# A change to a kernel

A Trainium2 kernel in Tile for eight cores. Each change is traced through the code before it is run; then its result is given, and at the end why.

## The inputs

From the reference program:

~~~python
D_MODEL = 1024
BATCH = 1
SEQ = 512
DEPTH = 1
NSA_HEADS = 8
NSA_KV_HEADS = 2
NSA_GROUP = NSA_HEADS // NSA_KV_HEADS
NSA_HEAD_DIM = 128
CMP_BLOCK = 32
CMP_STRIDE = 16
CMP_HIDDEN = 256
SEL_BLOCK = 64
SEL_TOPK = 16
WINDOW = 512
NSA_Q_BLOCK = 64
MLA_HEADS = 8
MLA_Q_RANK = 384
MLA_KV_RANK = 256
MLA_NOPE_DIM = 128
MLA_ROPE_DIM = 64
MLA_QK_DIM = MLA_NOPE_DIM + MLA_ROPE_DIM
MLA_V_DIM = 128
MLA_Q_BLOCK = 128
D_FF = 2816
CONV_WIDTH = 3
ROPE_THETA = 10000.0
NORM_EPS = 1e-6
NEG_INF = -1e30
SEL_FORCE = 1e9
W_NSA_Q = NSA_HEADS * NSA_HEAD_DIM
W_NSA_KV = NSA_KV_HEADS * NSA_HEAD_DIM
IN_SPLITS = (W_NSA_Q,
             W_NSA_KV, W_NSA_KV,
             W_NSA_KV, W_NSA_KV,
             W_NSA_KV, W_NSA_KV,
             3 * NSA_HEADS,
             MLA_Q_RANK, MLA_KV_RANK,
             MLA_ROPE_DIM,
             2 * D_MODEL)
IN_WIDTH = sum(IN_SPLITS)
IN_OFFSETS = tuple(int(v) for v in np.cumsum(IN_SPLITS)[:-1])
~~~

The reference program's inputs, by name, type and shape, before any split over the cores:

~~~text
x: bfloat16 [1, 512, 1024]
c: bfloat16 [1, 1024]
w_ada: bfloat16 [1, 1024, 6144]
b_ada: bfloat16 [1, 6144]
attn_norm: bfloat16 [1, 1024]
ffn_norm: bfloat16 [1, 1024]
w_in: bfloat16 [1, 1024, 5336]
nsa_q_norm: bfloat16 [1, 128]
nsa_kc_norm: bfloat16 [1, 128]
nsa_ks_norm: bfloat16 [1, 128]
nsa_kw_norm: bfloat16 [1, 128]
cmp_k_pe: bfloat16 [1, 32, 128]
cmp_k_w1: bfloat16 [1, 4096, 256]
cmp_k_w2: bfloat16 [1, 256, 128]
cmp_v_pe: bfloat16 [1, 32, 128]
cmp_v_w1: bfloat16 [1, 4096, 256]
cmp_v_w2: bfloat16 [1, 256, 128]
mla_cq_norm: bfloat16 [1, 384]
mla_ckv_norm: bfloat16 [1, 256]
w_uq: bfloat16 [1, 384, 1536]
w_ukv: bfloat16 [1, 256, 2048]
mla_q_norm: bfloat16 [1, 192]
mla_k_norm: bfloat16 [1, 192]
w_o: bfloat16 [1, 1024, 1024]
w_up: bfloat16 [1, 1024, 5632]
w_conv: bfloat16 [1, 3, 5632]
b_conv: bfloat16 [1, 5632]
w_down: bfloat16 [1, 2816, 1024]
~~~

## The kernel

This version passes the check below. Parts that the changes do not touch are left out, as marked.

~~~python
import numpy as np
import ml_dtypes
from concourse import bass, mybir
from concourse.kernels.custom_comms.mesh import tile_mesh_einops_device
BF = mybir.dt.bfloat16
F32 = mybir.dt.float32
HF = mybir.dt.float16
A = mybir.AluOpType
AF = mybir.ActivationFunctionType
AX = mybir.AxisListType
G = [list(range(8))]
EPS = 1e-6
NEG = -1e30
ds = bass.ds
def input_shard_spec():
    r = ("core_a", "core_b", "hbm")
    return {
        "c": (None, r),
        "w_ada": (None, r, None),
        "cmp_k_w1": (None, r, None),
        "cmp_v_w1": (None, r, None),
        "cmp_k_pe": (None, r, None),
        "cmp_v_pe": (None, r, None),
    }
def _consts():
# ... lines 26 to 42 left out
    for r in range(8):
        m = 1.0 if r < 4 else 0.0
        cc[r] = np.array([m, 1.0 - m, 1.0 / 384 if r < 4 else 1.0 / 256, -m], np.float32)
    ms = np.zeros((8, 2, 128), np.float16)
    for r in range(8):
        ms[r, 0 if r < 4 else 1] = 1.0
    return cb, ch, cs, cc, ms
def kernel(tc, ins, outs):
    nc = tc.nc
    V, S, P, T, Y = nc.vector, nc.scalar, nc.gpsimd, nc.tensor, nc.sync
# ... lines 53 to 63 left out
    def gather(dst, src, pat, stream=None):
        tile_mesh_einops_device(tc, dst, src, repeat=pat, replica_groups=G, stream=stream)
    def exchange(dst, src, pat, stream=None):
        tile_mesh_einops_device(tc, dst, src, rearrange=pat, replica_groups=G, stream=stream)
    with tc.sbuf_pool(name="sb", bufs=1) as sb, tc.sbuf_pool(name="wk", bufs=4) as wk, \
            tc.psum_pool(name="ps", bufs=2) as ps:
        def st(shape, dt, name, tag=None):
            return sb.tile(shape, dt, name=name, tag=tag or name)
        def wf(shape, dt=F32):
            return wk.tile(shape, dt, name="wf", tag="wf", bufs=2)
        def wb(shape, dt=HF):
            return wk.tile(shape, dt, name="wb", tag="wb", bufs=12)
        def tiny(n):
            return wk.tile([128, n], F32, name="tiny", tag="tiny", bufs=12)
        def sc4():
            return ps.tile([128, 512], F32, name="sc4", tag="sc4", bufs=4)
        def pt(shape, dt=HF):
            return ps.tile(shape, dt, name="pt", tag="pt")
        def po():
            return ps.tile([128, 512], F32, name="po", tag="po")
# ... lines 84 to 95 left out
        VT = st([77, 128], BF, "VT")
# ... lines 97 to 104 left out
        def load_gain(nm):
            n = ins[nm].shape[1]
            Y.dma_start(out=gr[:, goff[nm]:goff[nm] + n], in_=ins[nm][0:1, :])
# ... lines 108 to 138 left out
        def load_mid():
            V.tensor_copy(w1[0:1, 0, 0, 0:1], kvs[0:1, 0, 0, 0, 0:1])
            for kd, nm in enumerate(("cmp_k_w1", "cmp_v_w1")):
                Y.dma_start(out=w1[:, kd], in_=ins[nm][0].rearrange("(l p) n -> p l n", p=128))
            Y.dma_start(out=wukv[:], in_=ins["w_ukv"][0].rearrange("(a p) n -> p a n", p=128)[:, :, ds(pid * 256, 256)])
            Y.dma_start(out=wuq[:], in_=ins["w_uq"][0].rearrange("(a p) n -> p a n", p=128)[:, :, ds(pid * 192, 192)])
# ... lines 145 to 158 left out
        def load_late():
            for h in range(8):
                Y.dma_start(out=wadB[:, 512 * h:512 * h + 512], in_=ins["w_ada"][0][:, 2048 + 512 * h:2560 + 512 * h])
# ... lines 162 to 178 left out
        def filler(n, gate, w=512):
            fp = po()
            for _ in range(n):
                T.matmul(fp[:, 0:w], lhsT=gate, rhs=dum[:, 0:w], start=True, stop=True)
        def rsqrt(dst, ss, inv, n=1):
            V.tensor_scalar(dst, ss, inv, EPS, op0=A.mult, op1=A.add)
            P.tensor_tensor(dst, dst, nhalf[0:dst.shape[0], 0:n], op=A.pow)
        E = mybir.EngineType
        manual = tc.manual_schedule(engines={E.PE, E.DVE, E.Activation, E.SP})
        manual.__enter__()
        sc_t = st([128, 1], F32, "sc_t")
        S.activation(sc_t[:], cT[:], AF.Tanh, scale=0.5)
# ... lines 191 to 194 left out
        def mod_cols(wada, n, dst):
            mp = po()
            for i in range(n):
                T.matmul(mp[:, i:i + 1], lhsT=wada[:, i * 128:(i + 1) * 128], rhs=sc[:], start=True, stop=True)
            V.tensor_copy(dst, mp[:, 0:n])
# ... lines 200 to 212 left out
        for hf in range(2):
# ... lines 214 to 216 left out
            if hf == 0:
                V.tensor_copy(xT[:, 0:4, :], xt_ps[:])
            else:
                S.copy(xT[:, 4:8, :], xt_ps[:])
        xsrc = st([128, 4, 128], HF, "xsrc")
# ... lines 222 to 245 left out
        def rope64(out, x, cos, sin):
            n = x.shape[1]
            r1 = wb([128, n, 2, 64])
            r2 = wb([128, n, 2, 64])
            xm = x.rearrange("p n h d -> p (n h) d")
            V.tensor_tensor(r1[:].rearrange("p n h d -> p (n h) d"), xm, cos, op=A.mult)
            V.tensor_tensor(r2[:].rearrange("p n h d -> p (n h) d"), xm, sin, op=A.mult)
            V.tensor_tensor(out[:, :, 0, :], r1[:, :, 0, :], r2[:, :, 1, :], op=A.subtract)
            V.tensor_tensor(out[:, :, 1, :], r1[:, :, 1, :], r2[:, :, 0, :], op=A.add)
        def h4(t_):
            return t_.rearrange("p n (h d) -> p n h d", h=2)
# ... lines 257 to 268 left out
        GS = st([128, 128], HF, "GS")
# ... lines 270 to 304 left out
        def hmod(k):
            src = hTa[:, 4 * (k // 4):4 * (k // 4) + 4, k % 4, :]
            if k not in (2, 4, 6):
                V.tensor_scalar(hM[:, k], src, Aa[:, k:k + 1], Ba[:, k:k + 1], op0=A.mult, op1=A.add)
            else:
                S.activation(hM[:, k], src, AF.Identity, scale=Aa[:, k:k + 1], bias=Ba[:, k:k + 1])
        lss = st([128, 2], F32, "lss")
# ... lines 312 to 324 left out
        def q_mm(tp):
            qa = sc4()
            for u in range(2):
                for i, k in enumerate(korder):
                    T.matmul(qa[:, 131 * u:131 * u + 131], lhsT=hM[:, k, 2 * tp + u, :], rhs=wq[:, k, 0:131], start=(i == 0), stop=(i == 7))
            qpss[tp] = qa
        def bg_mm(tp):
            bg_ps = sc4()
            for u in range(2):
                for k in range(8):
                    T.matmul(bg_ps[:, 256 * u:256 * u + 256], lhsT=hM[:, k, 2 * tp + u, :], rhs=wqb[:, k, :], start=(k == 0), stop=(k == 7))
            S.activation(th[:, 2 * tp:2 * tp + 2, :], bg_ps[:].rearrange("p (a b) -> p a b", a=2), AF.Tanh, scale=0.5)
# ... lines 337 to 361 left out
        def q_tr(tp, qb):
            ts = slice(2 * tp, 2 * tp + 2)
            qt_ps = pt([128, 2, 128])
            for u in range(2):
                T.transpose(qt_ps[:, u, :], qb[:, u, :], identh)
            V.tensor_copy(qT[:, ts, :], qt_ps[:])
# ... lines 368 to 402 left out
        GK = st([128, 128], HF, "GK")
# ... lines 404 to 422 left out
        def u_scores(t, b):
            Sp = sc4()
            n = 128 * t
            if b < 2:
                ops = [(qT[:, t, :], kvR[:, 4 * b:4 * b + 4, 0, :])]
            else:
                ops = [(mN[:, 0, t, :], mN[:, 1]), (mR[:, 0, t, :], mR[:, 1])]
            last = len(ops) - 1
            if t > 0:
                for i, (l_, r_) in enumerate(ops):
                    T.matmul(Sp[:, 0:n], lhsT=l_, rhs=r_[:, 0:t, :], start=(i == 0), stop=(i == last))
            T.matmul(Sp[:, n:n + 128], lhsT=ident, rhs=mneg, start=True, stop=False)
            for i, (l_, r_) in enumerate(ops):
                T.matmul(Sp[:, n:n + 128], lhsT=l_, rhs=r_[:, t, :], start=False, stop=(i == last))
            state[t, b] = Sp
        def u_exp(t, b):
            n = 128 * (t + 1)
            Sp = state[t, b]
            V.tensor_reduce(nmx[:, t, b:b + 1], Sp[:, 0:n], axis=AX.X, op=A.max, negate=True)
            Pb = wk.tile([128, 512], HF, name="Pb", tag="Pb", bufs=4)
            S.activation(Pb[:, 0:n], Sp[:, 0:n], AF.Exp, scale=1.0, bias=nmx[:, t, b:b + 1],
                         accum_out=sums[:, t, b:b + 1])
            state[t, b] = Pb
        def u_scale(t, b):
            n = 128 * (t + 1)
            Pb = state[t, b]
            mul = tg3[:, t, 1 + b:2 + b] if b < 2 else 2.0
            V.reciprocal(sums[:, t, b:b + 1], sums[:, t, b:b + 1])
            V.tensor_scalar(Pb[:, 0:n], Pb[:, 0:n], sums[:, t, b:b + 1], mul, op0=A.mult, op1=A.mult)
        def u_tr(t, b):
            Pb = state[t, b]
            tp = pt([128, 4, 128])
            for i in range(t + 1):
                T.transpose(tp[:, i, :], Pb[:, i * 128:(i + 1) * 128], identh)
            PT = st([128, t + 1, 128], HF, "PT%d%d" % (t, b))
            if b == 1:
                S.copy(PT[:], tp[:, 0:t + 1, :])
            else:
                V.tensor_copy(PT[:], tp[:, 0:t + 1, :])
            state[t, b] = PT
        osrc = st([128, 2, 4, 2, 128], HF, "osrc")
        nosync = mybir.DependencyInfo(mybir.DependencyClass.NoSync, mybir.DependencyReason.DATA)
        def u_pv(t):
            O = po()
            for b in range(2):
                for i in range(t + 1):
                    T.matmul(O[:, 0:128], lhsT=state[t, b][:, i, :], rhs=kvR[:, 4 * b + i, 1, :], start=(b == 0 and i == 0), stop=False)
            last = T.matmul(O[:, 0:128], lhsT=PcT[:, t, :], rhs=vcc[:], start=False, stop=True)
            for i in range(t + 1):
                m_ = T.matmul(O[:, 128:256], lhsT=state[t, 2][:, i, :], rhs=mV[:, i, :], start=(i == 0), stop=(i == t))
                if i == 0:
                    tc.add_manual_dep(m_.ins, last.ins.name, nosync, reason="one open group per bank")
            ab = wb([128, 256])
            V.scalar_tensor_tensor(ab[:], th[:, t, :], 1.0, O[:, 0:256], op0=A.add, op1=A.mult)
            state[t, 3] = ab
        def u_out(t):
            ab = state[t, 3]
            ot = po()
            T.matmul(ot[:, 0:128], lhsT=ab[:, 0:128], rhs=identh, start=True, stop=False)
            T.matmul(ot[:, 0:128], lhsT=ab[:, 128:256], rhs=identh, start=False, stop=True)
            S.activation(osrc[:, t // 2, :, t % 2, :], ot[:, 0:128].unsqueeze(1).to_broadcast([128, 4, 128]), AF.Copy, scale=0.25)
# ... lines 484 to 504 left out
        def m_sq(tp):
            ts = slice(2 * tp, 2 * tp + 2)
            mq_, mk_, mvp = mst[tp]
            for i, src in ((1, mk_), (0, mq_)):
                for u in range(2):
                    S.activation(junk[:, 0:192], src[:, u, :], AF.Square, accum_out=mss[:, 2 * tp + u, i:i + 1])
            V.tensor_scalar(mss[:, ts, 1], mss[:, ts, 1], 1.0 / 192, EPS, op0=A.mult, op1=A.add)
            V.tensor_scalar(mss[:, ts, 0], mss[:, ts, 0], 192.0 * EPS, None, op0=A.add)
            m2 = mss[:, ts, :].rearrange("p a b -> p (a b)")
            P.tensor_tensor(m2, m2, nhalf[:, 0:4], op=A.pow)
            S.copy(mV[:, ts, :], mvp[:, 0:256].rearrange("p (a b) -> p a b", a=2))
        def m_ev(tp):
            ts = slice(2 * tp, 2 * tp + 2)
            mq_, mk_, mvp = mst[tp]
            mb = wk.tile([128, 2, 384], HF, name="mb", tag="mb", bufs=2)
            mx = wb([128, 2, 2, 64])
            for u in range(2):
                t = 2 * tp + u
                V.scalar_tensor_tensor(mx[:, u, 1, :], mk_[:, u, 128:192], mss[:, t, 1:2], gb[:, 576:640], op0=A.mult, op1=A.mult)
                V.scalar_tensor_tensor(mx[:, u, 0, :], mq_[:, u, 128:192], mss[:, t, 0:1], gb[:, 384:448], op0=A.mult, op1=A.mult)
            r1 = wb([128, 2, 4, 32])
            r2 = wb([128, 2, 4, 32])
            cos = cs[:, ts, 128:160].unsqueeze(2).to_broadcast([128, 2, 4, 32])
            sin = cs[:, ts, 160:192].unsqueeze(2).to_broadcast([128, 2, 4, 32])
            xm = mx[:].rearrange("p u i (h d) -> p u (i h) d", h=2)
            V.tensor_tensor(r1[:], xm, cos, op=A.mult)
            V.tensor_tensor(r2[:], xm, sin, op=A.mult)
            r1v = r1[:].rearrange("p u (i h) d -> p u i h d", h=2)
            r2v = r2[:].rearrange("p u (i h) d -> p u i h d", h=2)
            ov = mb[:, :, 256:384].rearrange("p u (i h d) -> p u i h d", i=2, h=2)
            V.tensor_tensor(ov[:, :, :, 0, :], r1v[:, :, :, 0, :], r2v[:, :, :, 1, :], op=A.subtract)
            V.tensor_tensor(ov[:, :, :, 1, :], r1v[:, :, :, 1, :], r2v[:, :, :, 0, :], op=A.add)
            for u in range(2):
                t = 2 * tp + u
                V.scalar_tensor_tensor(mb[:, u, 128:256], mk_[:, u, 0:128], mss[:, t, 1:2], GK[:], op0=A.mult, op1=A.mult)
            V.tensor_tensor(mb[:, :, 0:128], mq_[:, :, 0:128], mss[:, ts, 0:1].to_broadcast([128, 2, 128]), op=A.mult)
            mst[tp] = mb
        def m_tr(tp):
            ts = slice(2 * tp, 2 * tp + 2)
            mb = mst[tp]
            mt = pt([128, 2, 4, 128])
            for u in range(2):
                T.transpose(mt[:, u, 0, :], mb[:, u, 0:128], identh)
                T.transpose(mt[:, u, 1, :], mb[:, u, 128:256], identh)
                T.transpose(mt[0:64, u, 2, :], mb[:, u, 256:320], identh)
                T.transpose(mt[0:64, u, 3, :], mb[:, u, 320:384], identh)
            (V.tensor_copy if tp == 0 else S.copy)(mN[:, :, ts, :].rearrange("p a b c -> p b a c"), mt[:, :, 0:2, :])
            (V.tensor_copy if tp == 0 else S.copy)(mR[:, :, ts, :].rearrange("p a b c -> p b a c"), mt[0:64, :, 2:4, :])
        hid = st([128, 4, 31], HF, "hid")
        kcs = st([31, 1], F32, "kcs")
# ... lines 555 to 565 left out
            zpe = st([128, 4], F32, "zpe")
            V.tensor_copy(zpe[:], zp[:, 124:128])
            z = st([128, 4, 31], F32, "z")
            V.tensor_tensor(z[:], zp[:, 0:124].rearrange("p (a b) -> p a b", a=4), zpe[:].unsqueeze(2).to_broadcast([128, 4, 31]), op=A.add)
            zt = st([128, 4, 31], F32, "zt")
            S.activation(zt[:], z[:], AF.Tanh, scale=0.5)
            cst["z"] = (z, zt)
        def c_2():
            z, zt = cst["z"]
            V.tensor_scalar(zt[:], zt[:], 0.5, 0.5, op0=A.mult, op1=A.add)
            V.tensor_tensor(hid[:], zt[:], z[:], op=A.mult)
            kc_ps = po()
            for kd in range(2):
                for hf in range(2):
                    T.matmul(kc_ps[0:31, kd * 128:(kd + 1) * 128], lhsT=hid[:, kd * 2 + hf, :], rhs=w2[:, kd, hf, :],
                             start=(hf == 0), stop=(hf == 1))
            S.activation(junk[0:31, 0:128], kc_ps[0:31, 0:128], AF.Square, accum_out=kcs[:])
            S.copy(vcc[:], kc_ps[0:31, 128:256])
            cst["kc"] = kc_ps
        def c_3():
            kc_ps = cst["kc"]
            rsqrt(kcs[:], kcs[:], 1.0 / 128)
            kcb = st([31, 128], HF, "kcb")
            V.scalar_tensor_tensor(kcb[:], kc_ps[0:31, 0:128], kcs[:], gb[0:31, 128:256], op0=A.mult, op1=A.mult)
            cst["kcb"] = kcb
        def c_4():
            kct_ps = pt([128, 31])
            T.transpose(kct_ps[:, 0:31], cst["kcb"][:], identh[0:31, 0:31])
            V.tensor_copy(kcT[:], kct_ps[:, 0:31])
        Pc = st([128, 4, 31], HF, "Pc")
        cnm = st([128, 4], F32, "cnm")
        def c_5a(h):
            Sc = po()
            for t in (2 * h, 2 * h + 1):
                T.matmul(Sc[:, t * 31:(t + 1) * 31], lhsT=ident, rhs=cmask[:, t * 31:(t + 1) * 31], start=True, stop=False)
                T.matmul(Sc[:, t * 31:(t + 1) * 31], lhsT=qT[:, t, :], rhs=kcT[:], start=False, stop=True)
            cst["sc", h] = Sc
        def c_5b(h):
            Sc = cst["sc", h]
            ts = slice(2 * h, 2 * h + 2)
            V.tensor_reduce(cnm[:, ts], Sc[:, 62 * h:62 * h + 62].rearrange("p (t n) -> p t n", t=2), axis=AX.X, op=A.max, negate=True)
            V.tensor_scalar(cnm[:, ts], cnm[:, ts], 1e29, None, op0=A.min)
            for t in (2 * h, 2 * h + 1):
                S.activation(Pc[:, t, :], Sc[:, t * 31:(t + 1) * 31], AF.Exp, scale=1.0, bias=cnm[:, t:t + 1],
                             accum_out=sums[:, t, 3:4])
        cfc = st([128, 4], F32, "cfc")
        def c_6a(h):
            ts = slice(2 * h, 2 * h + 2)
            V.tensor_scalar(cfc[:, ts], sums[:, ts, 3], 1e-30, None, op0=A.max)
            V.reciprocal(cfc[:, ts], cfc[:, ts])
            V.tensor_tensor(cfc[:, ts], tg3[:, ts, 0], cfc[:, ts], op=A.mult)
            V.tensor_tensor(Pc[:, ts], Pc[:, ts], cfc[:, ts].unsqueeze(2).to_broadcast([128, 2, 31]), op=A.mult)
        def c_6b(h):
            ts = slice(2 * h, 2 * h + 2)
            pct = pt([128, 2, 128])
            for t in range(2):
                T.transpose(pct[0:31, t, :], Pc[:, 2 * h + t, :], identh)
            V.tensor_copy(PcT[:, ts], pct[0:31])
        mpart2 = st([128, 32], F32, "mpart2")
        mall2 = st([128, 8, 32], F32, "mall2")
        def mod2_a():
            mod_cols(wadB, 32, mpart2[:])
            gather(mall2[:], mpart2[:], "R p f -> S p R f", stream="mod")
        wo = st([128, 8, 256], BF, "wo")
        Afo = st([128, 2], F32, "Afo")
        gaA = st([128, 2], F32, "gaA")
        Bfh = st([128, 8], HF, "Bfh")
        gAF = st([128, 512], F32, "gAF")
        dg = st([128, 4, 128], HF, "dg", "xn")
        AxT = st([128, 2, 2, 128], F32, "AxT")
        def mod2_b():
            msum2 = st([128, 32], F32, "msum2")
            V.tensor_reduce(msum2[:], mall2[:].rearrange("p r c -> p c r"), axis=AX.X, op=A.add)
            V.tensor_tensor(msum2[:], msum2[:], vc[:, 16:48], op=A.add)
            Af = st([128, 8], F32, "Af")
            V.scalar_tensor_tensor(Af[:], msum2[:, 16:24], 1.0, vc[:, 56:64], op0=A.add, op1=A.mult)
            V.tensor_copy(Afo[:], Af[:, ds(q4 * 2, 2)])
            V.tensor_copy(Bfh[:], msum2[:, 8:16])
            gc = st([128, 2, 2], F32, "gc")
            V.tensor_copy(gc[:, 0, :], msum2[:, ds(q4 * 2, 2)])
            V.tensor_copy(gc[:, 1, :], msum2[:, ds(q4 * 2 + 24, 2)])
            V.tensor_tensor(gaA[:], gc[:, 0, :], Afo[:], op=A.mult)
            for i in range(4):
                S.activation(dg[:, i, :], identh, AF.Copy, scale=gc[:, i // 2, i % 2:i % 2 + 1])
        def mod2_c():
            gp = po()
            T.matmul(gp[:], lhsT=ones[:], rhs=dg[:], start=True, stop=True)
            S.copy(gAF[:], gp[:])
        def mod2_d():
            xqt = pt([128, 2, 2, 128], BF)
            for h in range(2):
                for f in range(2):
                    T.transpose(xqt[:, h, f, :], xq[:, h, 128 * f:128 * f + 128], ident)
            for f in range(2):
                S.activation(AxT[:, :, f, :], xqt[:, :, f, :], AF.Copy, scale=Afo[:, f:f + 1])
        WT = st([128, 3, 8], F32, "WT")
        WTh = st([128, 3, 4], F32, "WTh")
        WS = st([128, 3, 2], F32, "WS")
        D = st([128, 3, 2, 3, 128], HF, "D")
        yb = st([128, 3, 2, 514], HF, "yb")
        def conv_w():
            cw = pt([128, 3, 8], BF)
            for a in range(3):
                n = 128 if a < 2 else 96
                T.transpose(cw[0:n, a, 0:8], W4[:, a * 128:a * 128 + n], ident[0:8, 0:8])
            for n, sl in ((128, slice(0, 2)), (96, slice(2, 3))):
                V.tensor_copy(WT[0:n, sl, :], cw[0:n, sl, :])
                V.tensor_scalar(WTh[0:n, sl, 0:3], WT[0:n, sl, 0:3], 0.5, None, op0=A.mult)
                V.tensor_reduce(WS[0:n, sl, :], WT[0:n, sl, 0:6].rearrange("p a (v t) -> p a v t", v=2), axis=AX.X, op=A.add)
        def conv_d(a):
            n = 128 if a < 2 else 96
            for vg in range(2):
                for tp in range(3):
                    if (vg * 3 + tp) % 3 == 2:
                        P.tensor_scalar(D[0:n, a, vg, tp, 0:n], identh[0:n, 0:n], WT[0:n, a, vg * 3 + tp:vg * 3 + tp + 1], None,
                                        op0=A.mult)
                    else:
                        S.activation(D[0:n, a, vg, tp, 0:n], identh[0:n, 0:n], AF.Copy, scale=WT[0:n, a, vg * 3 + tp:vg * 3 + tp + 1])
        wup = st([128, 8, 2, 352], BF, "wup", "W12")
        wd = [st([128, 4, 3, 256], BF, "wd%d" % h, tg_) for h, tg_ in enumerate(("L6", "La6"))]
        def load_wo():
            V.tensor_copy(wo[0:1, 0, 0:1], latA[0:1, 0, 0, 0:1])
            wov = ins["w_o"][0].rearrange("(k p) n -> p k n", p=128)
            for h in range(2):
                Y.dma_start(out=wo[:, 4 * h:4 * h + 4], in_=wov[:, 4 * h:4 * h + 4, ds(q4 * 256, 256)])
        def load_ffn():
            V.tensor_copy(wup[0:1, 0, 0, 0:1], zA[0:1, 0, 0:1])
            wupv = ins["w_up"][0].rearrange("(k p) n -> p k n", p=128)
            for h in range(4):
                ks = slice(2 * h, 2 * h + 2)
                Y.dma_start(out=wup[:, ks, 0], in_=wupv[:, ks, ds(pid * 352, 352)])
                Y.dma_start(out=wup[:, ks, 1], in_=wupv[:, ks, ds(pid * 352 + 2816, 352)])
            wdv = ins["w_down"][0].rearrange("(r f) n -> f r n", r=8)
            for h, w_ in enumerate(wd):
                P.memset(w_[96:128, :, 2, :], 0.0)
                for a in range(3):
                    n = 128 if a < 2 else 96
                    Y.dma_start(out=w_[0:n, :, a, :], in_=wdv[128 * a:128 * a + n, 4 * h:4 * h + 4, ds(q4 * 256, 256)])
        bp = st([128, 3, 2], F32, "bp")
        cbias = st([128, 3, 2], F32, "cbias")
        cbh = st([128, 3, 2], F32, "cbh")
        def bprime():
            bp_ps = po()
            for a in range(3):
                n = 128 if a < 2 else 96
                for vg in range(2):
                    c0 = 2 * a + vg
                    for k in range(8):
                        T.matmul(bp_ps[0:n, c0:c0 + 1], lhsT=wup[:, k, vg, a * 128:a * 128 + n], rhs=Bfh[:, k:k + 1],
                                 start=(k == 0), stop=(k == 7))
            bpf = bp_ps[:, 0:6].rearrange("p (a v) -> p a v", a=3)
            for n, asl in ((128, slice(0, 2)), (96, slice(2, 3))):
                V.tensor_copy(bp[0:n, asl], bpf[0:n, asl])
                V.tensor_scalar(yb[0:n, asl, :, 0:2], bp[0:n, asl].unsqueeze(3).to_broadcast([n, asl.stop - asl.start, 2, 2]),
                                -1.0, None, op0=A.mult)
                V.tensor_tensor(cbias[0:n, asl], bp[0:n, asl], WS[0:n, asl], op=A.mult)
                V.tensor_tensor(cbias[0:n, asl], cbias[0:n, asl], WT[0:n, asl, 6:8], op=A.add)
                V.tensor_scalar(cbh[0:n, asl], cbias[0:n, asl], 0.5, None, op0=A.mult)
        manual.__exit__(None, None, None)
        manual = tc.manual_schedule(engines={E.SP})
        manual.__enter__()
        x1h = st([128, 2, 256], F32, "x1h")
        R = st([128, 512], F32, "R")
        h2a, acts, x1m = {}, {}, {}
        def o_ex(h):
            oA = st([128, 8, 128], HF, "oA%d" % h)
            exchange(oA[:], osrc[:, h].rearrange("p q b f -> p (q b) f"), "R p S f -> S p R f", stream="o%d" % h)
            x1m[h] = oA
        def x1_fa(h):
            oA = x1m[h]
            xp = po()
            for f in range(2):
                for k in range(8):
                    T.matmul(xp[:, 128 * f:128 * f + 128], lhsT=wo[:, k, 128 * f:128 * f + 128], rhs=oA[:, k, :],
                             start=(k == 0), stop=(k == 7))
            x1m[h, 0] = xp
        def x1_fb(h):
            xp = x1m[h, 0]
            h2s = st([128, 2, 128], BF, "h2s%d" % h)
            for f in range(2):
                V.scalar_tensor_tensor(h2s[:, f, :], xp[:, 128 * f:128 * f + 128], gaA[:, f:f + 1], AxT[:, h, f, :],
                                       op0=A.mult, op1=A.add)
            h2 = st([128, 8, 2, 128], BF, "h2a%d" % h, "A8" if h == 0 else "H8")
            gather(h2[:], h2s[:], "R p k t -> S p R k t", stream="x%d" % h)
            h2a[h] = h2
        def x1_ta(h):
            oA = x1m[h]
            x1p = po()
            for k in range(8):
                T.matmul(x1p[:, 0:256], lhsT=oA[:, k, :], rhs=wo[:, k, :], start=(k == 0), stop=(k == 7))
            x1m[h, 1] = x1p
        def x1_tb(h):
            x1p = x1m[h, 1]
            V.tensor_tensor(x1h[:, h, :], x1p[:, 0:256], gAF[:, 0:256], op=A.mult)
            V.tensor_tensor(x1h[:, h, :], x1h[:, h, :], xq[:, h, :], op=A.add)
            s1 = st([128, 1], F32, "s1%d" % h)
            S.activation(junk[:, 0:256], x1h[:, h, :], AF.Square, accum_out=s1[:])
            s1a = st([128, 8], F32, "s1a%d" % h)
            gather(s1a[:], s1[:], "R p o -> S p (R o)", stream="s%d" % h)
            x1m[h] = s1a
        def x1_r(h):
            s1a = x1m[h]
            rs = st([128, 2], F32, "rs%d" % h)
            V.tensor_reduce(rs[:], s1a[:].rearrange("p (q b) -> p b q", b=2), axis=AX.X, op=A.add)
            rsqrt(rs[:], rs[:], 1.0 / 1024, 2)
            rd = st([128, 2, 128], HF, "rd%d" % h)
            for t in range(2):
                V.tensor_scalar(rd[:, t, :], identh, rs[:, t:t + 1], None, op0=A.mult)
            r_ps = po()
            T.matmul(r_ps[:, 0:256], lhsT=ones[:], rhs=rd[:].rearrange("p a b -> p (a b)"), start=True, stop=True)
            S.copy(R[:, 256 * h:256 * h + 256], r_ps[:, 0:256])
        def up(h, a):
            n = 128 if a < 2 else 96
            yp = sc4()
            for vg in range(2):
                for k in range(8):
                    T.matmul(yp[0:n, 256 * vg:256 * vg + 256], lhsT=wup[:, k, vg, a * 128:a * 128 + n],
                             rhs=h2a[h][:, 2 * (k // 2):2 * (k // 2) + 2, k % 2, :], start=(k == 0), stop=(k == 7))
            V.tensor_tensor(yb[0:n, a, :, 2 + 256 * h:258 + 256 * h], yp[0:n, :].rearrange("p (v t) -> p v t", v=2),
                            R[0:n, 256 * h:256 * h + 256].unsqueeze(1).to_broadcast([n, 2, 256]), op=A.mult)
        asrcs = {}
        for h in range(2):
            for a in range(3):
                asrcs[h, a] = st([128, 4, 2, 128], BF, "asrc%d%d" % (h, a))
            P.memset(asrcs[h, 2][96:128], 0.0)
        def conv(h, a):
            n = 128 if a < 2 else 96
            cv = po()
            for vg in (1, 0):
                for tp in range(3):
                    T.matmul(cv[0:n, 256 * vg:256 * vg + 256], lhsT=D[0:n, a, vg, tp, 0:n],
                             rhs=yb[0:n, a, vg, 256 * h + tp:256 * h + tp + 256], start=(tp == 0), stop=(tp == 2))
            uv, ug = cv[0:n, 0:256], cv[0:n, 256:512]
            tg = wb([128, 256], BF)
            S.activation(tg[0:n, :], ug, AF.Tanh, scale=0.5, bias=cbh[0:n, a, 1:2])
            vh = wb([128, 256], BF)
            S.activation(vh[0:n, :], uv, AF.Identity, scale=0.5, bias=cbh[0:n, a, 0:1])
            gv = wb([128, 256], BF)
            V.scalar_tensor_tensor(gv[0:n, :], ug, cbias[0:n, a, 1:2], vh[0:n, :], op0=A.add, op1=A.mult)
            asrc = asrcs[h, a]
            V.scalar_tensor_tensor(asrc[0:n, 0].rearrange("p b t -> p (b t)"), tg[0:n, :], 1.0, gv[0:n, :], op0=A.add, op1=A.mult)
            V.tensor_copy(asrc[0:n, 1], asrc[0:n, 0])
            V.tensor_copy(asrc[0:n, 2:4], asrc[0:n, 0:2])
            act = st([128, 8, 128], BF, "act%d%d" % (h, a))
            exchange(act[:], asrc[:].rearrange("p q b t -> p (q b) t"), "R p S f -> S p R f", stream="a%d%d" % (h, a))
            acts[h, a] = act
        ov = outs[0][0].rearrange("(h b p) (q c) -> h b p q c", h=2, b=2, q=4)
        y2 = {}
        def down(h, a):
            if a == 0:
                y2[h] = sc4()
            for r in range(8):
                T.matmul(y2[h][:, 0:256], lhsT=acts[h, a][:, r, :], rhs=wd[r // 4][:, r % 4, a, :],
                         start=(r == 0 and a == 0), stop=(r == 7 and a == 2))
        def fin(h):
            yg = wf([128, 256])
            V.tensor_tensor(yg[:], y2[h][:, 0:256], gAF[:, 256:512], op=A.mult)
            x2 = st([128, 256], BF, "x2%d" % h)
            V.tensor_tensor(x2[:], yg[:], x1h[:, h, :], op=A.add)
            fn = st([128, 8, 256], BF, "fin%d" % h, "z4" if h == 0 else "Q6")
            gather(fn[:], x2[:], "R p f -> S p R f", stream="f%d" % h)
            fv = fn[:].rearrange("p (q b) c -> p b q c", b=2)
            Y.dma_start(out=ov[h, 0], in_=fv[:, 0])
            S.dma_start(out=ov[h, 1], in_=fv[:, 1])
        compress1()
        load_mid2()
        load_late()
        u_scores(1, 0)
        u_scores(1, 1)
        u_exp(1, 0)
        u_exp(1, 1)
        u_scores(0, 0)
        u_scores(0, 1)
        u_exp(0, 0)
        u_exp(0, 1)
        m_mm(0)
        m_sq(0)
        c_1()
        u_scale(1, 0)
        u_scale(1, 1)
        u_tr(1, 0)
        u_tr(1, 1)
        c_2()
        m_ev(0)
        c_3()
        qb1 = q_ev(1)
        bg_mm(0)
        bg_mm(1)
        m_tr(0)
        u_scale(0, 0)
        u_scale(0, 1)
        q_tr(1, qb1)
        u_tr(0, 0)
        u_tr(0, 1)
        c_4()
        u_scores(1, 2)
        u_scores(0, 2)
        c_5a(0)
        c_5b(0)
        conv_w()
        load_wo()
        load_ffn()
        manual.__exit__(None, None, None)
        manual = tc.manual_schedule(engines={E.SP, E.DVE, E.PE})
        manual.__enter__()
        u_exp(1, 2)
        u_exp(0, 2)
        mod2_a()
        m_mm(1)
        u_scale(1, 2)
        u_scale(0, 2)
        u_tr(1, 2)
        u_tr(0, 2)
        c_6a(0)
        c_6b(0)
        m_sq(1)
        u_pv(1)
        u_pv(0)
        u_scores(3, 0)
        u_out(1)
        u_out(0)
        o_ex(0)
        mod2_b()
        u_scores(3, 1)
        m_ev(1)
        mod2_d()
        m_tr(1)
        u_exp(3, 0)
        u_exp(3, 1)
        conv_d(0)
        c_5a(1)
        u_scores(2, 0)
        u_exp(2, 0)
        u_scale(3, 0)
        x1_fa(0)
        c_5b(1)
        u_scores(2, 1)
        u_tr(3, 0)
        x1_fb(0)
        u_exp(2, 1)
        u_scale(3, 1)
        u_scores(3, 2)
        u_tr(3, 1)
        c_6a(1)
        u_exp(3, 2)
        conv_d(1)
        u_scale(2, 0)
        u_scores(2, 2)
        c_6b(1)
        u_tr(2, 0)
        u_exp(2, 2)
        u_scale(2, 1)
        u_tr(2, 1)
        mod2_c()
        x1_ta(0)
        u_scale(3, 2)
        u_tr(3, 2)
        x1_tb(0)
        u_scale(2, 2)
        u_tr(2, 2)
        u_pv(3)
        u_pv(2)
        u_out(3)
        u_out(2)
        o_ex(1)
        x1_r(0)
        manual.__exit__(None, None, None)
        manual = tc.manual_schedule(engines={E.SP})
        manual.__enter__()
        conv_d(2)
        bprime()
        up(0, 0)
        up(0, 1)
        x1_fa(1)
        x1_fb(1)
        x1_ta(1)
        x1_tb(1)
        conv(0, 0)
        up(0, 2)
        conv(0, 1)
        x1_r(1)
        conv(0, 2)
        up(1, 0)
        up(1, 1)
        conv(1, 0)
        down(0, 0)
        up(1, 2)
        conv(1, 1)
        down(0, 1)
        conv(1, 2)
        down(0, 2)
        fin(0)
        for a in range(3):
            down(1, a)
        fin(1)
        manual.__exit__(None, None, None)
~~~

## The check

Each version is built for the chip and then run in the instruction-level simulator with its race detector on. The run must end, and the outputs must be finite and agree with the reference within bounds. A version can fail by a data race, a semaphore race, a deadlock, NaN or inf, wrong values, a read of memory that it has not written, or a refusal by the build. The simulator fills memory that was never written with NaN and refuses most reads of bytes that still belong to an earlier tile. Tile gives a tile its slot at its first write; tiles of one tag take their slots in the order in which the code first writes them, while other ready work may be reordered; a deadlock over slots is found when the kernel is built. The race detector takes semaphore waits and drains, with what follows from them, as order. Queue order serves between TensorE's matmuls and transposes, except in the row-tile case below; on another engine it does not order a compute instruction's write after an earlier compute instruction's read, whatever the distance. It also counts as data races, when nothing orders them, two engines on one PSUM bank and 32-partition quadrant, reads included; two matmuls from different row tiles of one tiling mode into one bank and quadrant; and two Pool instructions in which different Q7 cores both read or both write the same 16 partitions, the cores being counted from each operand's start partition. A wait on an engine's compute instruction covers its earlier compute instructions. Most reads of SBUF or PSUM bytes last written under another tensor's name are refused, padding included.

## Change 1, to the kernel above

~~~diff
--- before.py
+++ after.py
@@ -763,7 +763,7 @@
             s1a = st([128, 8], F32, "s1a%d" % h)
             gather(s1a[:], s1[:], "R p o -> S p (R o)", stream="s%d" % h)
             x1m[h] = s1a
-        def x1_r(h):
+        def x1_ra(h):
             s1a = x1m[h]
             rs = st([128, 2], F32, "rs%d" % h)
             V.tensor_reduce(rs[:], s1a[:].rearrange("p (q b) -> p b q", b=2), axis=AX.X, op=A.add)
@@ -771,6 +771,9 @@
             rd = st([128, 2, 128], HF, "rd%d" % h)
             for t in range(2):
                 V.tensor_scalar(rd[:, t, :], identh, rs[:, t:t + 1], None, op0=A.mult)
+            x1m[h, 2] = rd
+        def x1_rb(h):
+            rd = x1m[h, 2]
             r_ps = po()
             T.matmul(r_ps[:, 0:256], lhsT=ones[:], rhs=rd[:].rearrange("p a b -> p (a b)"), start=True, stop=True)
             S.copy(R[:, 256 * h:256 * h + 256], r_ps[:, 0:256])
@@ -788,7 +791,7 @@
             for a in range(3):
                 asrcs[h, a] = st([128, 4, 2, 128], BF, "asrc%d%d" % (h, a))
             P.memset(asrcs[h, 2][96:128], 0.0)
-        def conv(h, a):
+        def conv_a(h, a):
             n = 128 if a < 2 else 96
             cv = po()
             for vg in (1, 0):
@@ -800,6 +803,10 @@
             S.activation(tg[0:n, :], ug, AF.Tanh, scale=0.5, bias=cbh[0:n, a, 1:2])
             vh = wb([128, 256], BF)
             S.activation(vh[0:n, :], uv, AF.Identity, scale=0.5, bias=cbh[0:n, a, 0:1])
+            x1m[h, a, 3] = (ug, tg, vh)
+        def conv_b(h, a):
+            n = 128 if a < 2 else 96
+            ug, tg, vh = x1m[h, a, 3]
             gv = wb([128, 256], BF)
             V.scalar_tensor_tensor(gv[0:n, :], ug, cbias[0:n, a, 1:2], vh[0:n, :], op0=A.add, op1=A.mult)
             asrc = asrcs[h, a]
@@ -889,6 +896,7 @@
         u_scores(3, 1)
         m_ev(1)
         mod2_d()
+        mod2_c()
         m_tr(1)
         u_exp(3, 0)
         u_exp(3, 1)
@@ -898,11 +906,13 @@
         u_exp(2, 0)
         u_scale(3, 0)
         x1_fa(0)
+        x1_fb(0)
         c_5b(1)
         u_scores(2, 1)
         u_tr(3, 0)
-        x1_fb(0)
+        x1_ta(0)
         u_exp(2, 1)
+        x1_tb(0)
         u_scale(3, 1)
         u_scores(3, 2)
         u_tr(3, 1)
@@ -916,44 +926,46 @@
         u_exp(2, 2)
         u_scale(2, 1)
         u_tr(2, 1)
-        mod2_c()
-        x1_ta(0)
+        conv_d(2)
+        bprime()
         u_scale(3, 2)
         u_tr(3, 2)
-        x1_tb(0)
+        x1_ra(0)
         u_scale(2, 2)
         u_tr(2, 2)
         u_pv(3)
         u_pv(2)
         u_out(3)
         u_out(2)
+        x1_rb(0)
         o_ex(1)
-        x1_r(0)
-        manual.__exit__(None, None, None)
-        manual = tc.manual_schedule(engines={E.SP})
-        manual.__enter__()
-        conv_d(2)
-        bprime()
         up(0, 0)
         up(0, 1)
         x1_fa(1)
+        x1_ta(1)
         x1_fb(1)
-        x1_ta(1)
+        conv_a(0, 0)
         x1_tb(1)
-        conv(0, 0)
         up(0, 2)
-        conv(0, 1)
-        x1_r(1)
-        conv(0, 2)
+        conv_b(0, 0)
+        conv_a(0, 1)
+        conv_a(0, 2)
+        conv_b(0, 1)
+        x1_ra(1)
         up(1, 0)
+        conv_b(0, 2)
+        x1_rb(1)
         up(1, 1)
-        conv(1, 0)
+        conv_a(1, 0)
         down(0, 0)
         up(1, 2)
-        conv(1, 1)
+        conv_b(1, 0)
+        conv_a(1, 1)
         down(0, 1)
-        conv(1, 2)
+        conv_a(1, 2)
+        conv_b(1, 1)
         down(0, 2)
+        conv_b(1, 2)
         fin(0)
         for a in range(3):
             down(1, a)
~~~

### Trace

1. The diff in order.
 - `x1_r` splits. `x1_ra` makes `rs`, `rd` and stores `x1m[h, 2]`. `x1_rb` makes `r_ps` (tag po) and writes `R[:, 256 * h:256 * h + 256]`.
 - `conv` splits. `conv_a` writes `cv` (po), `tg`, `vh` (tag wb) and stores `x1m[h, a, 3]`. `conv_b` reads `ug`, which lies in `cv`, and makes `gv`, `asrc` and the exchange.
 - `mod2_c()` moves up behind `mod2_d()` (one po tile, `gAF`).
 - `x1_fb(0)` moves up behind `x1_fa(0)`. `x1_ta(0)` and `x1_tb(0)` move into the middle of the batch for units 2 and 3.
 - `conv_d(2)`, `bprime()` and `x1_ra(0)` move ahead of `u_pv(3)`; `x1_rb(0)` goes before `o_ex(1)`.
 - The exit and re-entry of the manual schedule go, so PE and DVE keep code order to the end.
 - The tail is interleaved anew: `x1_ta(1)` before `x1_fb(1)`, the halves of conv spread out, `x1_ra(1)`, `up(1, 0)`, `conv_b(0, 2)`, `x1_rb(1)`, `up(1, 1)`.

2. Dictionary keys. Could `x1m[h, 2]` or `x1m[h, a, 3]` overwrite a live entry? The keys in use are `h`, `(h, 0)` and `(h, 1)`; the new ones are `(h, 2)` and a triple. `x1m[h]` is `oA` for `x1_fa` and `x1_ta`, then `s1a` from `x1_tb`. In the new order both `x1_ta(0)` and `x1_ta(1)` precede their `x1_tb`. Each key holds the tile its reader expects.

3. `mod2_c` moved. Its operands are `ones` and `dg`; `dg` is filled in `mod2_b` by `S.activation(dg[:, i, :], ...)`, which stands earlier. It fills `gAF` by `S.copy(gAF[:], gp[:])`. The first reader of `gAF` is `x1_tb(0)`, later in the code. Written before read.

4. The po slots, two of them, in the middle region. First writes run: gp, `Sc` of `c_5a(1)`, `xp` of `x1_fa(0)`, `x1p` of `x1_ta(0)`, `bp_ps`, `O` of 3, `O` of 2, two `ot`, `r_ps`. Can PE wait on a DVE read that itself sits behind later PE work?
 - `xp` needs gp released: an S copy, free of later PE work.
 - `x1p` needs `Sc` or `xp` released: `x1_fb(0)` and `c_5b(1)` both stand before `x1_ta(0)`.
 - `bp_ps` needs a slot of `Sc` or `x1p`; the readers in `c_5b(1)` and `x1_tb(0)` are earlier in the code.
 - `O` of 3 and `O` of 2 need `x1p` and `bp_ps`: `bprime` reads `bp_ps` on V at once.
 - The `ot` pair needs both `O` tiles, read inside `u_pv`; `r_ps` needs an `ot`, read by S.
 No cycle here.

5. `bprime` and `conv_d(2)` earlier. `wup` is loaded by `load_ffn()` before the region, `Bfh` comes from `mod2_b`, and `WS` and `WT` from `conv_w()`. All writers precede. `bprime` writes columns 0:2 of `yb` only, and `up` writes from column 2 on. Operand kinds are unchanged: PSUM is read by V, and P touches only SBUF.

6. `x1_ra(0)` ahead of `u_scale(2, 2)`. Does DVE wait for a gather that needs later DVE work? The gather of `s1` follows `x1_tb(0)`, whose inputs are `x1p`, `gAF`, `xq`. Every core runs the same order, and nothing after `x1_ra(0)` feeds that gather. `P.tensor_tensor` in `rsqrt` works on the same partitions in and out and rests on `rs` alone.

7. The po slots of the tail: `r_ps`, `xp` of 1, `x1p` of 1, then `cv` of (0,0), (0,1), (0,2).
 - `x1p` of 1 takes the slot of `r_ps`, read by S.
 - `cv` of (0,0) needs `xp` of 1: `x1_fb(1)` stands just before it.
 - `cv` of (0,1) needs `x1p` of 1: `x1_tb(1)` precedes.
 - `cv` of (0,2) needs `cv` of (0,0), last read in `conv_b(0, 0)`, which precedes `conv_a(0, 1)`.
 - `r_ps` of 1 needs `cv` of (0,1): `conv_b(0, 1)` precedes.
 - `cv` of (1,0) needs `cv` of (0,2): `conv_b(0, 2)` precedes. (1,1) needs `r_ps` of 1, read by S; (1,2) needs (1,0), with `conv_b(1, 0)` before.
 PE and DVE can both advance in code order.

8. Tag wb has 12 slots. At most two convs are open (`tg`, `vh` each) plus a `gv`; each closes in `conv_b`. Far from 12 live tiles. sc4 has four slots; each `up` tile is read by V inside `up`, and `y2[0]` holds one until `fin(0)`, `y2[1]` another.

9. `R`, read by every `up`. The line is `R[0:n, 256 * h:256 * h + 256].unsqueeze(1)`. Its only printed writer is in `x1_rb`: `S.copy(R[:, 256 * h:256 * h + 256], r_ps[:, 0:256])`.
 - h = 0: `x1_rb(0)` stands before `o_ex(1)`, and `up(0, 0)` comes after. Columns 0 to 255 are written first.
 - h = 1: the call list reads `x1_ra(1)`, `up(1, 0)`, `conv_b(0, 2)`, `x1_rb(1)`, `up(1, 1)`. So `up(1, 0)` reads `R[0:128, 256:512]`, and the write to those columns comes two calls later.
 Does `x1_ra(1)` write any of `R`? It writes `rs` and `rd` only. Does `x1_rb(0)` cover more than 256 columns? It covers columns 0:256.

10. Could ordering put the write first anyway? Tile draws dependencies from code order, so the later S copy becomes a write after the V read and waits for it. DVE is manual as well, so the V instruction of `up(1, 0)` keeps its place. The `r_ps` matmul follows the `up(1, 0)` matmuls on PE too. On every schedule the read comes first. No race arises, since the dependency is tracked, and no deadlock, since the read waits for nothing missing.

11. What do the bytes hold? `R = st([128, 512], F32, "R")` is named there and gets its slot at the write of `x1_rb(0)`, under tag `R`. Columns 256:512 are unwritten under that name: never-written fill, or a former tile's bytes if the tag is shared in a left-out line. Either is a bad read. Its product would go into `yb[0:128, 0, :, 258:514]` and on to `conv_a(1, 0)`.

12. Remaining places. `conv_a(0, ...)` reads `yb` columns 0 to 257, and `up(1, ...)` writes 258 to 513, so the spread introduces no overlap. `up(1, 1)` and `up(1, 2)` follow `x1_rb(1)` and are sound. Lines of `c_1`, `compress1`, `m_mm`, `q_ev`, `load_mid2` and `_consts` are left out and do not bear on this.

13. Weighing. The slot orders and the moved calls hold. The read of the second half of `R` in `up(1, 0)` before `x1_rb(1)` is certain on every schedule. NaN downstream would be its consequence; the read itself comes first. The forecast is a failure by a read of memory not yet written.

Verdict before the run: it reads memory that it has not written, or goes out of bounds (chance of passing: 3 in 100).

### Result

The version read memory that it had not written, or went out of bounds.

~~~text
concourse.bass_interp.WorkerFailure: Worker process crashed during simulation: 1 (exit code 1), 3 (exit code 1), 6 (exit code 1)
Worker 1 raised RuntimeError: Attempt to read data for sbuf tensor R_526 (id: 122) accessed memory that's uninitialized
(The other workers' errors are in this exception's `raised`, and on stderr.)
~~~

## Trying a fix

Step 9 found this fault. The message's sbuf tensor `R_526` is the tile named "R"; worker 1's error says its bytes are uninitialized, and the errors of workers 3 and 6 are not printed. The repair must put `x1_rb(1)` before `up(1, 0)`, keeping the po order.

~~~diff
--- before.py
+++ after.py
@@ -953,7 +953,7 @@
         conv_b(0, 1)
         x1_ra(1)
-        up(1, 0)
         conv_b(0, 2)
         x1_rb(1)
+        up(1, 0)
         up(1, 1)
         conv_a(1, 0)
~~~

Columns 256:512 of `R` are now written before any `up(1, a)` reads them. The po tiles keep their order: `r_ps` of 1 still follows `conv_b(0, 1)`, and `cv` of (1, 0) still follows `conv_b(0, 2)`. The sc4 order is also unchanged. The remaining risk is a fault in the rest of the reordered tail that the early stop hid; the trace shows none, so a pass is likely. Chance of passing: 90 in 100.

The patched version passed the check.

The run confirms that writing columns 256 to 511 of `R` before `up(1, 0)` cures the fault; the patched version was not run on a chip. On PE the matmuls of `up(1, 0)` now stand behind the `r_ps` matmul. "The repair must put" is too strong: only the read of `R` by the V instruction of `up(1, 0)` has to follow, not its matmuls. If the whole helper is moved, directly behind `x1_ra(1)` is another place before `up(1, 0)` (not run), and there too `conv_b(0, 1)` already precedes.

## Why change 1 failed

The deciding rule comes from the code plus Tile's dependency tracking: dependencies follow code order, so the late write waits for the early read and cannot supply its value. In the starting kernel `x1_r(1)`, which held both halves, stood before `up(1, 0)`.

A chip would meet the fault too (not run): the code would scale the first feature block of the second token half by whatever those SBUF bytes hold.

The trace in hindsight. Step 9 decided it, and step 10 rightly showed that no schedule puts the write first. One small misstatement: step 6 says the `P.tensor_tensor` "rests on `rs` alone"; it also takes `nhalf[0:dst.shape[0], 0:n]`. That changes nothing here. The po orders of steps 4 and 7 recount correctly from the printed calls, and the patched version keeps them. Step 11 left open whether the bytes were unwritten or a former tile's; "uninitialized" fits the first, and the fault is the same either way.

To carry over. When a helper is split into a producing half and a publishing half and the calls are interleaved anew, find which half writes the shared tile, and check for each index that this half, not the first one, is called before every reader of that slice that needs its value.
